# A change to a kernel

A Trainium2 kernel in Tile for eight cores. Each change is traced through the code before it is run; then its result is given, and at the end why.

## The inputs

From the reference program:

~~~python
D_MODEL = 1024
BATCH = 1
SEQ = 256
DEPTH = 2
ATTN_HEAD_DIM = 64
ATTN_GROUPS = ((128, 1), (512, 4), (2048, 16))
ATTN_HEADS_PER_GROUP = 4
ATTN_HEADS = ATTN_HEADS_PER_GROUP * len(ATTN_GROUPS)
ATTN_WIDTH = ATTN_HEADS * ATTN_HEAD_DIM
ATTN_OUT_WIDTH = ATTN_HEADS_PER_GROUP * ATTN_HEAD_DIM
BAND_BLOCK = 128
CONV_WIDTH = 3 * D_MODEL // 4
CONV_K = 3
HGRN_HEAD_DIM = 128
HGRN_WIDTH = 3 * D_MODEL // 4
HGRN_HEADS = HGRN_WIDTH // HGRN_HEAD_DIM
HGRN_CHUNK = 64
LB_FLOOR = 1e-30
N_BRANCHES = 3
SPLIT_SIZES = (ATTN_WIDTH,) * 3 + (CONV_WIDTH,) * 3 + (HGRN_WIDTH,) * 4 + (D_MODEL,) * N_BRANCHES
IN_COLS = sum(SPLIT_SIZES)
D_FF_DENSE = 2816
N_EXPERTS = 8
TOP_K = 2
D_FF_EXPERT = 3584
N_DENSE = (DEPTH + 1) // 2
N_MOE = DEPTH // 2
RMS_EPS = 1e-6
NEG_BIG = -1e30
kernel_name = "hybrid_dilated_attn_shortconv_hgrn2_moe"
_drawn_inputs = setup_float32
def setup_float32(seed: int = 0) -> dict:
    key = jax.random.key(0)
    ks = jax.random.split(key, 22)
    f32 = jnp.float32
    def nrm(k, shape, fan_in):
        return jax.random.normal(k, shape, f32) * (fan_in ** -0.5)
    def gain(k, shape):
        return 1.0 + 0.1 * jax.random.normal(k, shape, f32)
    return {
        "x": jax.random.normal(ks[0], (BATCH, SEQ, D_MODEL), f32),
        "attn_norm": gain(ks[1], (DEPTH, D_MODEL)),
        "ffn_norm": gain(ks[2], (DEPTH, D_MODEL)),
        "w_in": nrm(ks[3], (DEPTH, D_MODEL, IN_COLS), D_MODEL),
        "q_norm": gain(ks[4], (DEPTH, ATTN_HEAD_DIM)),
        "k_norm": gain(ks[5], (DEPTH, ATTN_HEAD_DIM)),
        "conv_w": nrm(ks[6], (DEPTH, CONV_K, CONV_WIDTH), CONV_K),
        "hgrn_lower_bounds": 0.5 * jax.random.normal(ks[7], (DEPTH, HGRN_WIDTH), f32),
        "hgrn_out_norm": gain(ks[8], (DEPTH, HGRN_HEAD_DIM)),
        "w_proj_a": nrm(ks[9], (DEPTH, ATTN_OUT_WIDTH, D_MODEL), ATTN_OUT_WIDTH),
        "w_proj_b": nrm(ks[10], (DEPTH, CONV_WIDTH, D_MODEL), CONV_WIDTH),
        "w_proj_c": nrm(ks[11], (DEPTH, HGRN_WIDTH, D_MODEL), HGRN_WIDTH),
        "w_out": nrm(ks[12], (DEPTH, D_MODEL, D_MODEL), D_MODEL),
        "dense_w1": nrm(ks[13], (N_DENSE, D_MODEL, D_FF_DENSE), D_MODEL),
        "dense_w3": nrm(ks[14], (N_DENSE, D_MODEL, D_FF_DENSE), D_MODEL),
        "dense_w2": nrm(ks[15], (N_DENSE, D_FF_DENSE, D_MODEL), D_FF_DENSE),
        "router_w": nrm(ks[16], (N_MOE, D_MODEL, N_EXPERTS), D_MODEL),
        "moe_w1": nrm(ks[17], (N_MOE, N_EXPERTS, D_MODEL, D_FF_EXPERT), D_MODEL),
        "moe_w3": nrm(ks[18], (N_MOE, N_EXPERTS, D_MODEL, D_FF_EXPERT), D_MODEL),
        "moe_w2": nrm(ks[19], (N_MOE, N_EXPERTS, D_FF_EXPERT, D_MODEL), D_FF_EXPERT),
    }
def setup_float32(seed=0):
    import zlib
    import numpy as np
    out = dict(_drawn_inputs(seed))
    spreads = {}
    factors = {'k_norm': 2.928, 'hgrn_lower_bounds': 3.389}
    for name, (base, spread) in spreads.items():
        noise = np.random.default_rng([zlib.crc32(name.encode()), seed]).standard_normal(out[name].shape)
        drawn = base * np.exp(spread * noise) if base else spread * noise
        out[name] = __import__('jax').numpy.asarray(drawn.astype(out[name].dtype))
    for name, factor in factors.items():
        out[name] = (out[name] * factor).astype(out[name].dtype)
    return out
def setup_inputs():
    return {k: jnp.asarray(v).astype(jnp.bfloat16) for k, v in setup_float32(0).items()}
~~~

## The kernel

This version passes the check below. Parts that the changes do not touch are left out, as marked.

~~~python
import numpy as np
import ml_dtypes
import concourse.bass as bass
from concourse import mybir
BF = mybir.dt.bfloat16
F32 = mybir.dt.float32
I32 = mybir.dt.int32
F16 = mybir.dt.float16
ALU = mybir.AluOpType
ACT = mybir.ActivationFunctionType
AX = mybir.AxisListType
EPS = 1e-6
LEVELS = (64, 32, 16, 8, 4, 2, 1)
CAP = 96
MOE_BUFS = 7
AHEAD = 1200 << 10
LN_SHIFT = float(2.0 ** 40)
BIG = 43.0
LN_OFF = float(40.0 * np.log(2.0))
GROUP = [list(range(8))]
AXES = ("core_a", "core_b", "hbm")
def input_shard_spec():
# ... lines 23 to 34 left out
def _hgrn_constants():
    p = np.arange(128)[:, None]
    c = np.arange(128)[None, :]
    m, mask = [], []
    for h in LEVELS:
        r = c // (2 * h) * 2 * h + h - 1
        m.append(np.where(c <= r, (p > c) & (p <= r), (p > r) & (p <= c)))
        blk = np.repeat(np.arange(128 // (2 * h)), h)
        mask.append((p // (2 * h) == blk) & (p % (2 * h) < h))
    iota = np.tile(np.arange(3 * CAP), (128, 1))
    return (
        np.concatenate(m + [p > c, p <= c, iota], axis=1).astype(np.float16),
        np.concatenate([np.eye(128), p < c] + mask, axis=1).astype(np.float32),
    )
def _attention_bias():
    t = np.arange(256)[:, None]
    s = np.arange(256)[None, :]
    out = []
    for window, d in ((128, 1), (512, 4), (2048, 16)):
        ok = (s <= t) & ((t - s) % d == 0) & ((t - s) // d <= window // d)
        out.append(np.where(ok, 0.0, -1e30))
    b = np.stack(out, axis=1).astype(np.float32)
    return b.reshape(2, 128, 768)
def kernel(tc, ins, outs):
    nc = tc.nc
# ... lines 60 to 66 left out
    with es:
        ent = es.enter_context
        cst = ent(tc.sbuf_pool(name="cst", bufs=1))
        wts = ent(tc.sbuf_pool(name="wts", bufs=1))
        moe = ent(tc.sbuf_pool(name="moe", bufs=MOE_BUFS))
        wk = ent(tc.sbuf_pool(name="wk", bufs=1))
        psh = ent(tc.psum_pool(name="psh", bufs=3))
        psa = ent(tc.psum_pool(name="psa", bufs=3))
        psc = ent(tc.psum_pool(name="psc", bufs=2))
        def bank(chain="h", dt=F32):
            pool = {"h": psh, "a": psa, "c": psc}[chain]
            n = 512 if dt == F32 else 1024
            return pool.tile([128, n], dt, name="b" + chain, tag="b" + chain)
        mm = nc.tensor.matmul
        V, S, P = nc.vector, nc.scalar, nc.gpsimd
        def after(inst, earlier):
            tc.add_manual_dep(inst.ins, earlier.ins.name, mybir.DependencyInfo(mybir.DependencyClass.NoSync, mybir.DependencyReason.DATA), reason="order")
            return inst
        xin = wk.tile([128, 2, 1024], BF, name="xin", tag="t0")
        xv = ins["x"][0].rearrange("(a p) f -> p a f", p=128)
        for a in range(2):
            nc.sync.dma_start(out=xin[:, a, :], in_=xv[:, a, :])
        pid = nc.sync.partition_id()
        head = pid % 6
        slot = pid // 2
        qhalf = pid % 2
        vpid = nc.vector.partition_id()
        small = ent(nc.allow_non_contiguous_dma(reason="small parameter vectors"))
        bulk = []
        def load(out, in_):
            d = nc.sync.dma_start(out=out, in_=in_)
            n = 2 * int(np.prod(out.shape))
            if out.shape[-1] < 256:
                n *= 2
            if bulk:
                after(d, bulk[-1][0])
            behind = n
            for earlier, m in reversed(bulk):
                behind += m
                if behind > AHEAD:
                    tc.add_manual_dep(d.ins, earlier.ins.name, mybir.DependencyInfo(mybir.DependencyClass.Sync, mybir.DependencyReason.DATA), reason="pace")
                    break
            bulk.append((d, n))
            return d
        def halves(out, in_):
            n = out.shape[1] // 2
            load(out[:, 0:n], in_[:, 0:n])
            load(out[:, n:], in_[:, n:])
        W = {}
        def load_proj(l):
            w = ins["w_in"][l].rearrange("(k p) f -> p k f", p=128)
            hg = wts.tile([128, 8, 4, 128], BF, name="w_hg", tag="w_hg")
            for j in range(3):
                halves(hg[:, :, j, :], w[:, :, bass.ds(4608 + j * 768 + head * 128, 128)])
            if l == 0:
                load(hf[:, 0:1152], c_f16[:, 0:1152])
            at = wts.tile([128, 8, 3, 3, 64], BF, name="w_at", tag="w_at")
            for j in (1, 2, 0):
                for g in range(3):
                    load(at[:, :, j, g, :], w[:, :, bass.ds(j * 768 + g * 256 + slot * 64, 64)])
            if l == 0:
                for i in range(2):
                    load(cw_b[:, 3 * i:3 * i + 3], ins["conv_w"][i].rearrange("j c -> c j")[bass.ds(pid * 96, 96), :])
                load(hb[:, 128:704], c_b16[:, 128:704])
                load(abias[:], c_bias[:, :, :].rearrange("h t s -> (h t) s")[bass.ds(qhalf * 128, 128), :])
            cv = wts.tile([128, 8, 3, 96], BF, name="w_cv", tag="w_cv")
            for j in range(3):
                load(cv[:, :, j, :], w[:, :, bass.ds(2304 + j * 768 + pid * 96, 96)])
            halves(hg[:, :, 3, :], w[:, :, bass.ds(6912 + head * 128, 128)])
            W[l] = (hg, at, cv)
        def load_gates(l):
            w = ins["w_in"][l].rearrange("(k p) f -> p k f", p=128)
            gt = wts.tile([128, 8, 3, 128], BF, name="w_gt", tag="w_gt")
            for j in range(3):
                halves(gt[:, :, j, :], w[:, :, bass.ds(7680 + j * 1024 + pid * 128, 128)])
            W[l] += (gt,)
        def load_merge(l):
            wpa = wts.tile([64, 4, 128], BF, name="wpa", tag="wpa")
            load(wpa[:], ins["w_proj_a"][l].rearrange("(h e) f -> e h f", e=64))
            wpb = wts.tile([128, 6, 128], BF, name="wpb", tag="wpb")
            load(wpb[:].rearrange("p k f -> p (k f)"), ins["w_proj_b"][l].rearrange("(p k) f -> p (k f)", k=6))
            wpc = wts.tile([128, 6, 128], BF, name="wpc", tag="wpc")
            load(wpc[:], ins["w_proj_c"][l].rearrange("(k p) f -> p k f", p=128))
            wo = wts.tile([128, 8, 128], BF, name="wo", tag="wo")
            load(wo[:].rearrange("p k f -> p (k f)"), ins["w_out"][l].rearrange("(p k) f -> p (k f)", k=8))
            W[l] += (wpa, wpb, wpc, wo)
        ones = cst.tile([128, 128], BF, name="ones")
        nc.vector.memset(ones[:], 1.0)
        ones4 = cst.tile([128, 512], BF, name="ones4")
        nc.vector.memset(ones4[:], 1.0)
        def warm(n, src=None, chain="c"):
            b = bank(chain)
            src = ones[:] if src is None else src
            for _ in range(n):
                mm(b[:, 0:256], src, ones4[0:src.shape[0], 0:256], start=True, stop=True, skip_group_check=True)
        warm(18)
        hb = cst.tile([128, hb_np.shape[1]], BF, name="hb")
        ident, trib, MASK = hb[:, 0:128], hb[:, 128:256], hb[:, 256:704]
        hf = cst.tile([128, hf_np.shape[1]], F16, name="hf")
        M_KQ, M_GT, M_LE, iota = hf[:, 0:896], hf[:, 896:1024], hf[:, 1024:1152], hf[:, 1152:1152 + 3 * CAP]
        gr = cst.tile([32, 128], BF, name="gr")
        nc.scalar.dma_start(out=gr[0:16, :], in_=ins["attn_norm"].rearrange("l (k p) -> (l k) p", p=128))
        nc.scalar.dma_start(out=gr[16:32, :], in_=ins["ffn_norm"].rearrange("l (k p) -> (l k) p", p=128))
        nc.scalar.dma_start(out=hb[:, 0:128], in_=c_b16[:, 0:128])
        S.preload_act_table_set("natural_log_exp_and_others")
        og_b = cst.tile([128, 2], BF, name="og_b")
        qkg = cst.tile([64, 4], BF, name="qkg")
        for l in range(2):
            nc.gpsimd.dma_start(out=qkg[:, l:l + 1], in_=ins["q_norm"][l].rearrange("(p o) -> p o", o=1))
            nc.gpsimd.dma_start(out=qkg[:, 2 + l:3 + l], in_=ins["k_norm"][l].rearrange("(p o) -> p o", o=1))
            nc.gpsimd.dma_start(out=og_b[:, l:l + 1], in_=ins["hgrn_out_norm"][l].rearrange("(p o) -> p o", o=1))
        abias = cst.tile([128, 768], BF, name="abias")
        cw_b = cst.tile([96, 6], BF, name="cw_b")
        load_proj(0)
        lbb = cst.tile([128, 2, 128], BF, name="lbb")
        for l in range(2):
            load(lbb[:, l, :], ins["hgrn_lower_bounds"][l:l + 1, bass.ds(head * 128, 128)].broadcast_to([128, 128]))
        gf = cst.tile([128, 4, 8], F32, name="gf")
        tb = bank("c", BF)
        nc.tensor.transpose(tb[:, 0:32], gr[:], ident[0:32, 0:32])
        V.tensor_copy(gf[:].rearrange("p l k -> p (l k)"), tb[:, 0:32])
        gown = cst.tile([128, 4], F32, name="gown")
        qks = cst.tile([64, 2], F32, name="qks")
        nc.vector.scalar_tensor_tensor(out=qks[:], in0=qkg[:, 0:2], scalar=0.125, in1=qkg[:, 2:4], op0=ALU.mult, op1=ALU.mult)
        ogn = cst.tile([128, 2], F32, name="ogn")
        V.tensor_scalar(out=ogn[:], in0=og_b[:], scalar1=-1.0, scalar2=None, op0=ALU.mult)
        cw = cst.tile([96, 6], F32, name="cw")
        nc.vector.tensor_copy(cw[:], cw_b[:])
        taps = cst.tile([96, 6, 96], BF, name="taps")
        def diagonals(l):
            for j in range(3 * l, 3 * l + 3):
                P.tensor_scalar(out=taps[:, j, :], in0=ident[0:96, 0:96], scalar1=cw[:, j:j + 1], scalar2=None, op0=ALU.mult)
        diagonals(0)
        eps_t = cst.tile([128, 1], F32, name="eps_t")
        nc.vector.memset(eps_t[:], EPS)
        onesf = cst.tile([128, 128], F32, name="onesf")
        P.memset(onesf[:], 1.0)
        identf = cst.tile([128, 128], F32, name="identf")
        P.tensor_copy(identf[:], ident)
        def softplus(out, in_):
            S.activation(out=out, in_=in_, func=ACT.Exp)
            return S.activation(out=out, in_=out, func=ACT.Ln, bias=1.0)
        def sigmoid_neg(out, in_):
            V.tensor_scalar(out=out, in0=in_, scalar1=BIG, scalar2=None, op0=ALU.min)
            softplus(out, out)
            return S.activation(out=out, in_=out, func=ACT.Exp, scale=-1.0)
        def flat(n, name):
            return moe.tile([128, n], BF, name=name, tag=name[:4])
        def load_dense():
            w1 = flat(4096, "mw13_1")[:, 0:2816].rearrange("p (k f) -> p k f", k=8)
            w3 = flat(4096, "mw13_2")[:, 0:2816].rearrange("p (k f) -> p k f", k=8)
            halves(w1, ins["dense_w1"][0].rearrange("(k p) f -> p k f", p=128))
            halves(w3, ins["dense_w3"][0].rearrange("(k p) f -> p k f", p=128))
            w2 = [flat(2048, "mw2x_1").rearrange("p (k f) -> p k f", k=2), flat(2048, "mw2x_2")]
            halves(w2[0], ins["dense_w2"][0][0:256, :].rearrange("(k p) f -> p k f", p=128))
            load(w2[1][0:96, 0:1024], ins["dense_w2"][0][256:352, :])
            W["dense"] = (w1, w3, [w2[0][:, 0, :], w2[0][:, 1, :], w2[1][:, 0:1024]])
        rwo = cst.tile([128, 8], BF, name="rwo")
        zeros = cst.tile([128, 128], BF, name="zeros")
        P.memset(zeros[:], 0.0)
        G = 14
        def load_moe(g, start=None, tiles=None):
            put = start or (lambda out, in_: halves(out, in_))
            w13, w2 = tiles or (flat(4096, "mw13"), flat(2048, "mw2x"))
            w13 = w13[:, 0:4096].rearrange("p (c k f) -> p c k f", c=2, k=8)
            w2 = w2[:, 0:2048].rearrange("p (k f) -> p k f", k=2)
            cs = bass.ds(256 * g, 256)
            put(out=w13[:, 0], in_=ins["moe_w1"][0, 0].rearrange("(k p) f -> p k f", p=128)[:, :, cs])
            put(out=w13[:, 1], in_=ins["moe_w3"][0, 0].rearrange("(k p) f -> p k f", p=128)[:, :, cs])
            put(out=w2, in_=ins["moe_w2"][0, 0][cs, :].rearrange("(k p) f -> p k f", p=128))
            return w13[:, 0], w13[:, 1], w2
        @contextlib.contextmanager
        def exchanges(dsts):
            with tc.collective(replica_groups=GROUP, shared_outs=[d[:] for d in dsts], sems=len(dsts)) as cc:
                sems, incs = list(cc.sems), {}
                def start(i, src, **how):
                    incs[i] = cc.remote_dma_broadcast_einops(dsts[i][:], src, remote_sem=sems[i], **(how or {"repeat": "R p f -> S p R f"}))
                def land(i):
                    cc.wait_inc(sems[i], incs[i], acquire=[dsts[i][:]])
                def send(i, src, **how):
                    start(i, src, **how)
                    land(i)
                yield start, land, send, cc.rebase
        load_merge(0)
        load_gates(0)
        load(hf[:, 1152:], c_f16[:, 1152:])
        load_dense()
        ss = wk.tile([128, 2], F32, name="ss", tag="ss")
        for a in range(2):
            junk = wk.tile([128, 1024], BF, name="junk", tag="ec")
            S.activation(out=junk[:], in_=xin[:, a, :], func=ACT.Square, accum_out=ss[:, a:a + 1])
        xg = wk.tile([128, 8, 256], BF, name="xg", tag="xg", bufs=2)
        tbs = [bank("h", BF), bank("a", BF)]
        for a in range(2):
# ... lines 261 to 263 left out
        for k in range(8):
            src = tbs[k // 4][:, (k % 4) * 256:(k % 4) * 256 + 256]
            if k % 2:
                S.activation(out=xg[:, k, 0:256], in_=src, func=ACT.Copy, scale=gf[:, 0, k:k + 1])
            else:
                V.tensor_scalar(out=xg[:, k, 0:256], in0=src, scalar1=gf[:, 0, k:k + 1], scalar2=None, op0=ALU.mult)
        xsb = wk.tile([128, 2, 128], BF, name="xsb", tag="xb")
        V.tensor_copy(xsb[:], xin[:, :, bass.ds(vpid * 128, 128)])
        V.tensor_copy(gown[:], gf[:, :, bass.ds(vpid, 1)].rearrange("p l o -> p (l o)"))
        xs = wk.tile([128, 256], F32, name="xs", tag="xs", bufs=2)
        def own_slice():
            b = bank("c", BF)
            for a in range(2):
                nc.tensor.transpose(b[:, a * 128:a * 128 + 128], xsb[:, a, :], ident)
            V.tensor_copy(xs[:], b[:, 0:256])
            return xs, times_gain(xs, 2)
        def rms(ss):
            r = wk.tile([128, 2], F32, name="rcol", tag="rcol")
            S.activation(out=r[:], in_=ss[:], func=ACT.Ln, scale=1.0 / 1024, bias=eps_t[:])
            S.activation(out=r[:], in_=r[:], func=ACT.Exp, scale=-0.5)
            return r
        def gathered(st):
            ss = wk.tile([128, 2], F32, name="ss", tag="ss")
            V.tensor_reduce(out=ss[:], in_=st[:].rearrange("p r (h a) -> p a r h", a=2), axis=AX.XY, op=ALU.add)
            return rms(ss)
        def spread(rcol, on=None):
            dr = wk.tile([128, 2, 128], F32, name="dr", tag="dr")
            rb = bank("c")
            for a in range(2):
                (on or P).tensor_scalar(out=dr[:, a, :], in0=ident, scalar1=rcol[:, a:a + 1], scalar2=None, op0=ALU.mult)
                mm(rb[:, a * 128:a * 128 + 128], onesf[:], dr[:, a, :], start=True, stop=True, skip_group_check=True)
            rrow = wk.tile([128, 256], F32, name="rrow", tag="rrow")
            S.activation(out=rrow[:], in_=rb[:, 0:256], func=ACT.Copy)
            return rrow[:]
        def mixer(l, xg, xs, rcol, gi):
            hg, at, cv, wpa, wpb, wpc, wo, gt = W[l]
            sig = wk.tile([128, 2, 256], F32, name="sig", tag="sig")
            sf = wk.tile([128, 2, 256], F32, name="sf", tag="sf")
            qs = wk.tile([128, 2, 128], BF, name="qs", tag="qs")
            vv = wk.tile([128, 2, 128], BF, name="vv", tag="vv")
            pbs = []
            for a in range(2):
                pb = bank("h")
                for k in range(8):
                    mm(pb[:, 0:384], xg[:, k, a * 128:a * 128 + 128], hg[:, k, 0:3, :], start=k == 0, stop=k == 7)
                pbs.append(pb)
            if l == 0:
                warm(16)
            rneg = wk.tile([128, 2], F32, name="rneg", tag="rneg")
            V.tensor_scalar(out=rneg[:], in0=rcol[:], scalar1=-1.0, scalar2=None, op0=ALU.mult)
            rkv = wk.tile([128, 3, 1], F32, name="rkv", tag="rkv")
            V.tensor_copy(rkv[:, 0:2, 0], rcol[:])
            V.tensor_copy(rkv[:, 2, :], rcol[:, bass.ds(vqh, 1)])
            apb = []
            for a in range(3):
                pb = bank("a")
                for k in range(8):
                    if a < 2:
                        mm(pb[:, 0:384], xg[:, k, a * 128:a * 128 + 128], at[:, k, 1:3, :, :], start=k == 0, stop=k == 7)
                    else:
                        mm(pb[:, 0:192], xg[:, k, bass.ds(tqh * 128, 128)], at[:, k, 0, :, :], start=k == 0, stop=k == 7)
                apb.append(pb)
# ... lines 326 to 333 left out
            lh = wk.tile([128, 2, 128], F16, name="lh", tag="lh")
# ... lines 335 to 341 left out
            kb = wk.tile([128, 2, 128], BF, name="kb", tag="kb")
            V.tensor_scalar(out=kb[:], in0=f, scalar1=-1.0, scalar2=1.0, op0=ALU.mult, op1=ALU.add)
            rrow = spread(rcol)
            r2 = wk.tile([96, 256], F32, name="r2", tag="dr")
            P.tensor_tensor(out=r2[:], in0=rrow[0:96], in1=rrow[0:96], op=ALU.mult)
            r2row = r2[:]
            def gate(n, lo, lhs):
                pb = bank("c")
                for j in range(n):
# ... lines 351 to 367 left out
            gm = wk.tile([128, 256], F32, name="gm", tag="gm")
            sg = wk.tile([128, 4, 256], F32, name="sg", tag="sg")
            def hgrn_gate():
                gate(1, 0, lambda j: hg[:, :, 3, :])
                P.tensor_tensor(out=gm[:], in0=gm[:], in1=sg[:, 0, :], op=ALU.mult)
            if l:
                hgrn_gate()
            va = wk.tile([128, 2, 3, 64], BF, name="va", tag="va")
            sqa = wk.tile([128, 3, 3, 64], F32, name="sqa", tag="sqa")
            rq = wk.tile([128, 3, 3], F32, name="rq", tag="rq")
# ... lines 378 to 387 left out
            nrm = wk.tile([128, 9, 64], BF, name="nrm", tag="nrm")
            for a, pb in enumerate(apb):
                V.tensor_tensor(out=nrm[:, a * 3:a * 3 + 3, :], in0=pb[:, 0:192].rearrange("p (g e) -> p g e", g=3), in1=rq[:, a, :].unsqueeze(2).broadcast_to([128, 3, 64]), op=ALU.mult)
            kT = wk.tile([64, 3, 2, 128], BF, name="kT", tag="kT")
            qT = wk.tile([64, 3, 128], BF, name="qT", tag="qT")
# ... lines 393 to 403 left out
            mx = wk.tile([128, 2], F32, name="mx", tag="mx")
# ... lines 405 to 413 left out
            nmax = wk.tile([128, 1], F32, name="nmax", tag="nmax")
            V.tensor_scalar(out=nmax[:], in0=mx[:, 0:1], scalar1=mx[:, 1:2], scalar2=-1.0, op0=ALU.max, op1=ALU.mult)
            pr = wk.tile([128, 768], BF, name="pr", tag="pr")
            dd = wk.tile([128, 2], F32, name="dd", tag="dd")
# ... lines 418 to 420 left out
            den = wk.tile([128, 1], F32, name="den", tag="den")
            V.tensor_tensor(out=den[:], in0=dd[:, 0:1], in1=dd[:, 1:2], op=ALU.add)
            V.reciprocal(out=den[:], in_=den[:])
            dg = wk.tile([128, 128], BF, name="dg", tag="dg")
            V.tensor_scalar(out=dg[:], in0=ident, scalar1=den[:], scalar2=None, op0=ALU.mult)
            pT = wk.tile([128, 768], BF, name="pT", tag="pT")
            for lo, hi in ((0, 4), (4, 6)):
# ... lines 428 to 430 left out
                if lo == 0:
                    S.activation(out=pT[:, 0:512], in_=pt[:], func=ACT.Copy)
                else:
                    S.activation(out=pT[:, 512:768], in_=pt[:, 0:256], func=ACT.Copy)
            ob = bank("a")
            for j in range(6):
                mm(ob[0:64, 0:128], va[:, j % 2, j // 2, :], pT[:, j * 128:j * 128 + 128], start=j == 0, stop=j == 5)
            ma = wk.tile([64, 128], BF, name="ma", tag="ma")
# ... lines 439 to 441 left out
            QE = wk.tile([128, 2, 7, 128], BF, name="QE", tag="QE")
            KE = wk.tile([128, 2, 7, 128], BF, name="KE", tag="KE")
            kqT = wk.tile([128, 2, 2, 128], BF, name="kqT", tag="kqT")
            lT = wk.tile([128, 2, 128], BF, name="lT", tag="lT")
            for a in range(2):
                E = wk.tile([128, 8, 128], BF, name="E", tag="E", bufs=2)
                for part in range(2):
                    d = bank("h")
                    n = 512 if part == 0 else 384
                    mm(d[:, 0:n], lh[:, a, :], M_KQ[:, part * 512:part * 512 + n], start=True, stop=True, skip_group_check=True)
                    if part:
                        mm(d[:, 384:512], lh[:, a, :], M_LE if a else M_GT, start=True, stop=True, skip_group_check=True)
                    S.activation(out=E[:, part * 4:part * 4 + 4, :].rearrange("p j t -> p (j t)"), in_=d[:], func=ACT.Exp, scale=-1.0)
                g3 = bank("h")
                mm(g3[:, 0:128], kb[:, a, :], ident, start=True, stop=True, skip_group_check=True)
                mm(g3[:, 128:256], qs[:, a, :], ident, start=True, stop=True, skip_group_check=True)
                S.activation(out=kqT[:, a, :, :].rearrange("p c t -> p (c t)"), in_=g3[:, 0:256], func=ACT.Copy)
                V.tensor_tensor(out=KE[:, a, :, :], in0=E[:, 0:7, :], in1=kqT[:, a, 0:1, :].broadcast_to([128, 7, 128]), op=ALU.mult)
                V.tensor_tensor(out=QE[:, a, :, :], in0=E[:, 0:7, :], in1=kqT[:, a, 1:2, :].broadcast_to([128, 7, 128]), op=ALU.mult)
                P.tensor_tensor(out=lT[:, a, :], in0=kqT[:, a, a, :], in1=E[:, 7, :], op=ALU.mult)
            sc = wk.tile([128, 2, 576], BF, name="sc", tag="sc")
            scL = wk.tile([128, 128], BF, name="scL", tag="scL")
            for a in range(2):
# ... lines 465 to 471 left out
                if a == 1:
                    mm(s2[:, 128:256], lT[:, 0, :], lT[:, 1, :], start=True, stop=True, skip_group_check=True)
                    S.activation(out=scL[:], in_=s2[:, 128:256], func=ACT.Copy)
            oT = bank()
            for a in range(2):
# ... lines 477 to 483 left out
            sqo = wk.tile([128, 256], BF, name="sqo", tag="sqo")
            S.activation(out=sqo[:], in_=oT[:, 0:256], func=ACT.Square)
            so = bank("h")
            mm(so[:, 0:256], ones[:], sqo[:], start=True, stop=True)
            rn = wk.tile([128, 256], F32, name="rn", tag="rn")
            S.activation(out=rn[:], in_=so[:, 0:256], func=ACT.Ln, scale=1.0 / 128, bias=eps_t[:])
            S.activation(out=rn[:], in_=rn[:], func=ACT.Exp, scale=-0.5)
            V.scalar_tensor_tensor(out=rn[:], in0=oT[:, 0:256], scalar=ogn[:, l:l + 1], in1=rn[:], op0=ALU.mult, op1=ALU.mult)
            mc = wk.tile([128, 256], BF, name="mc", tag="mc")
            V.tensor_tensor(out=mc[:], in0=gm[:], in1=rn[:], op=ALU.mult)
            c1, c2 = bank("c"), bank("c")
            for j, o in ((0, c1[0:96, 0:256]), (2, c1[0:96, 256:512]), (1, c2[0:96, 0:256])):
                for k in range(8):
                    mm(o, cv[:, k, j, :], xg[:, k, 0:256], start=k == 0, stop=k == 7, skip_group_check=True)
            xb = wk.tile([96, 2, 256], F32, name="xbb", tag="xc")
            S.activation(out=xb[:, 0, :], in_=c1[0:96, 0:256], func=ACT.Copy)
            S.activation(out=xb[:, 1, :], in_=c2[0:96, 0:256], func=ACT.Copy)
            P.tensor_tensor(out=xb[:, 0, :], in0=xb[:, 0, :], in1=r2row, op=ALU.mult)
            P.tensor_tensor(out=xb[:, 1, :], in0=xb[:, 1, :], in1=rrow[0:96], op=ALU.mult)
            u = wk.tile([96, 258], BF, name="uc", tag="u")
            P.memset(u[:, 0:2], 0.0)
            V.tensor_tensor(out=u[:, 2:258], in0=c1[0:96, 256:512], in1=xb[:, 0, :], op=ALU.mult)
            for j in range(3):
                mm(c2[0:96, 256:512], taps[:, 3 * l + j, :], u[:, 2 - j:258 - j], start=j == 0, stop=j == 2, skip_group_check=True)
            mb = wk.tile([96, 256], BF, name="mb", tag="mb")
            V.tensor_tensor(out=mb[:], in0=c2[0:96, 256:512], in1=xb[:, 1, :], op=ALU.mult)
            if l:
                load_more(0)
            eb = wk.tile([128, 6, 256], BF, name="eb", tag="eb")
            ec = wk.tile([128, 8, 256], BF, name="ec", tag="ec")
            ea = wk.tile([64, 8, 128], BF, name="ea", tag="ea")
            em = wk.tile([128, 8, 256], BF, name="em", tag="t0")
            xn = slices_of_x(36 if l else 4)
            with exchanges([eb, ea, ec, em, *xn]) as (start, land, send, _):
                start(0, mb[:], repeat="R (p j) t -> S (R p) j t", sizes={"j": 6})
                start(1, ma[:])
                start(2, mc[:])
                for n in range(3):
                    land(n)
                return merge(l, xg, xs, gi, rrow, gate, sg, eb, ea, ec, em, xn, start, land, send)
        def merge(l, xg, xs, gi, rrow, gate, sg, eb, ea, ec, em, xn, start, land, send):
            hg, at, cv, wpa, wpb, wpc, wo, gt = W[l]
            gate(2, 1, lambda j: gt[:, :, j, :])
            gate(1, 3, lambda j: gt[:, :, 2, :])
            if l:
                load_more(1)
            warm(12)
            if l == 0:
                xs = own_slice()
            mg = wk.tile([128, 3, 256], F32, name="mg", tag="xc")
            def branch(i, pairs):
                y = bank("ahc"[i])
                for n, (w, e) in enumerate(pairs):
                    mm(y[:, 0:256], w, e, start=n == 0, stop=n == len(pairs) - 1)
                V.tensor_tensor(out=mg[:, i, :], in0=y[:, 0:256], in1=sg[:, 1 + i, :], op=ALU.mult)
            branch(1, [(wpb[:, r, :], eb[:, r, :]) for r in range(6)])
            branch(0, [(wpa[:, h, :], ea[:, 2 * h:2 * h + 2, :].rearrange("p r t -> p (r t)")) for h in range(4)])
            warm(6)
            V.tensor_tensor(out=mg[:, 0, :], in0=mg[:, 0, :], in1=mg[:, 1, :], op=ALU.add)
            branch(2, [(wpc[:, r, :], ec[:, r, :]) for r in range(6)])
            mgb = wk.tile([128, 256], BF, name="mgb", tag="mgb")
            V.tensor_tensor(out=mgb[:], in0=mg[:, 0, :], in1=mg[:, 2, :], op=ALU.add)
            send(3, mgb[:], repeat="R (p j) t -> S (R p) j t", sizes={"j": 8})
            warm(16, mgb[:, 0:128])
            xd = bank("c")
            for r in range(8):
                mm(xd[:, 0:256], wo[:, r, :], em[:, r, :], start=r == 0, stop=r == 7)
            return residual(xs, xd[:, 0:256], gi, xn, lambda i, xb: start(4 + i, xb), lambda i: land(4 + i), l == 1)
        marks = []
        def slices_of_x(n):
            return wk.tile([128, 8, 256], BF, name="xg", tag="xg", bufs=2), wk.tile([128, 8, n], BF, name="st", tag="st")
        def residual(xs, delta, gi, dst, start, land, route=False):
            xg, st = dst
            xb = wk.tile([128, 256], BF, name="xb", tag="xb")
            gained = V.scalar_tensor_tensor(out=xb[:], in0=delta, scalar=gown[:, gi:gi + 1], in1=xs[1][:], op0=ALU.mult, op1=ALU.add)
            xn = wk.tile([128, 256], F32, name="xs", tag="xs", bufs=2)
            marks.append(after(V.tensor_tensor(out=xn[:], in0=delta, in1=xs[0][:], op=ALU.add), gained))
            warm(5)
            if route:
                xt = wk.tile([128, 256], BF, name="xt", tag="mgb")
                tb = bank("a", BF)
                for a in range(2):
                    nc.tensor.transpose(tb[:, a * 128:a * 128 + 128], xb[:, a * 128:a * 128 + 128], ident)
                V.tensor_copy(xt[:], tb[:, 0:256])
            else:
                start(0, xb[:])
            sq = wk.tile([128, 256], BF, name="sq", tag="sqo")
            S.activation(out=sq[:], in_=xn[:], func=ACT.Square)
            n = 18 if route else 2
            sb = bank("a")
            for a in range(2):
                cols = slice(a * 128, a * 128 + 128)
                if route:
                    mm(sb[:, 2 + 8 * a:10 + 8 * a], xb[:, cols], rwo[:], start=True, stop=True, skip_group_check=True)
                mm(sb[:, a:a + 1], sq[:, cols], ones[:, 0:1], start=True, stop=True, skip_group_check=True)
            so = wk.tile([128, 2 * n], BF, name="so", tag="so")
            V.tensor_copy(so[:, 0:n], sb[:, 0:n])
            V.tensor_tensor(out=so[:, n:], in0=sb[:, 0:n], in1=so[:, 0:n], op=ALU.subtract)
            start(1, so[:])
            if route:
                start(0, xt[:])
                land(1)
                return xg, xn, st, lambda: land(0)
            land(0)
            land(1)
            warm(16, xb[:, 128:256])
            return xg, (xn, times_gain(xn, gi + 2 if gi < 2 else gi - 1)), gathered(st)
        def times_gain(xn, gi):
            x = wk.tile([128, 256], F32, name="xsg", tag="xsg")
            P.tensor_scalar(out=x[:], in0=xn[:], scalar1=gown[:, gi:gi + 1], scalar2=None, op0=ALU.mult)
            return x
        def dense(xg, xs, rcol, gi):
            ey = wk.tile([128, 8, 256], BF, name="ey", tag="ec")
            xn = slices_of_x(4)
            with exchanges([ey, *xn]) as (start, land, send, _):
                return dense_body(xg, xs, rcol, gi, ey, xn, start, land, send)
        def dense_body(xg, xs, rcol, gi, ey, xn, start, land, send):
            w1, w3, w2 = W["dense"]
            rrow = spread(rcol, V)
            act = wk.tile([128, 3, 256], BF, name="act", tag="pr")
            for j in range(3):
                n = 128 if j < 2 else 96
                pb = bank("c" if j == 1 else "h")
                for c, w in ((0, w1), (1, w3)):
                    for k in range(8):
                        mm(pb[0:n, c * 256:c * 256 + 256], w[:, k, j * 128:j * 128 + n], xg[:, k, 0:256], start=k == 0, stop=k == 7, skip_group_check=True)
                h = wk.tile([128, 2, 256], F32, name="h13", tag="E", bufs=2)
# ... lines 611 to 613 left out
            my = wk.tile([128, 8, 256], BF, name="my", tag="sg")
            after(S.preload_act_table_set("natural_log_exp_and_others"), silu)
            for c in range(4):
                pb = bank("hahc"[c])
                for d in range(2):
                    for j in range(3):
                        n = 128 if j < 2 else 96
                        dd = c * 2 + d
                        mm(pb[:, d * 256:d * 256 + 256], w2[j][0:n, dd * 128:dd * 128 + 128], act[0:n, j, :], start=j == 0, stop=j == 2, skip_group_check=True)
                dst = my[:, c * 2:c * 2 + 2, :].rearrange("p d t -> p (d t)")
                if c % 2 == 0:
                    V.tensor_copy(dst, pb[:])
                else:
                    S.activation(out=dst, in_=pb[:], func=ACT.Copy)
            send(0, my[:], rearrange="R p S f -> S p R f")
            warm(14, my[:, 7, 0:128])
            xd = bank("c")
            for r in range(8):
                mm(xd[:, 0:256], ident, ey[:, r, :], start=r == 0, stop=r == 7)
            return residual(xs, xd[:, 0:256], gi, xn, lambda i, xb: start(1 + i, xb), lambda i: land(1 + i))
        vqh = vpid % 2
        tqh = nc.tensor.partition_id() % 2
        state = mixer(0, xg, None, rms(ss), 2)
        state = dense(*state, 1)
        load_proj(1)
        load(rwo[:], ins["router_w"][0][bass.ds(pid * 128, 128), :])
        mw = [load_moe(g) for g in range(3)]
        load_merge(1)
        load_gates(1)
        mw += [load_moe(g) for g in range(3, MOE_BUFS)]
        def load_more(part):
            def over(tag, n):
                return wts.tile([128, n], BF, name=tag + "_m", tag=tag)
            if part == 0:
                mw.append(load_moe(MOE_BUFS, tiles=(over("w_hg", 4096), over("w_cv", 2304))))
                return
            mw.append(load_moe(MOE_BUFS + 1, tiles=(over("w_at", 4608), over("w_gt", 3072))))
            mw.extend(load_moe(g) for g in range(MOE_BUFS + 2, G))
        lbv = cst.tile([128, 128], F32, name="lbv")
        oml = cst.tile([128, 128], F32, name="oml")
        after(V.tensor_tensor(out=lbv[:], in0=lbb[:, 0, :], in1=lbb[:, 1, :], op=ALU.subtract), marks[-1])
        diagonals(1)
        sigmoid_neg(lbv[:], lbv[:])
        V.tensor_scalar(out=oml[:], in0=lbv[:], scalar1=-1.0, scalar2=1.0, op0=ALU.mult, op1=ALU.add)
        V.tensor_scalar(out=lbv[:], in0=lbv[:], scalar1=1e-30, scalar2=None, op0=ALU.max)
        xg, xs, st, land_x = mixer(1, *state, 3)
        def cleared(chain, stop=False):
            y = [bank(chain), bank(chain)]
            for b in y:
                mm(b[:, :], zeros[:], ones4[:], start=True, stop=stop, skip_group_check=True)
            return y
        yt = cleared("c")
        warm(12, chain="a")
        ls = wk.tile([128, 18], F32, name="ls")
        V.tensor_reduce(out=ls[:], in_=st[:].rearrange("p r (h c) -> p c r h", h=2), axis=AX.XY, op=ALU.add)
        lo = ls[:, 2:18].rearrange("p (a e) -> p a e", a=2)
        rcol = rms(ls[:, 0:2])
        top = wk.tile([128, 2, 8], F32, name="top")
        for a in range(2):
            V.max(out=top[:, a, :], in_=lo[:, a, :])
        selb = wk.tile([128, 2, 8], BF, name="selb")
        V.tensor_tensor(out=selb[:], in0=lo, in1=top[:, :, 1:2].broadcast_to([128, 2, 8]), op=ALU.is_ge)
        pb = bank("h")
# ... lines 677 to 681 left out
        own = wk.tile([128, 2, 2, 1], F32, name="own")
        V.tensor_tensor(out=own[:, 1], in0=selb[:, :, bass.ds(vpid, 1)], in1=rcol[:].unsqueeze(2), op=ALU.mult)
        pos = wk.tile([128, 3, 8], F32, name="pos")
        V.tensor_copy(pos[:].rearrange("p a e -> p (a e)"), pb[:, 0:24])
        V.tensor_copy(own[:, 0], pos[:, 0:2, bass.ds(vpid, 1)])
        def dispatch(places):
            pm = wk.tile([128, 2, CAP], BF, name="pm", tag="pm")
            for a in range(2):
                V.tensor_scalar(out=pm[:, a, :], in0=places, scalar1=own[:, 0, a, :], scalar2=own[:, 1, a, :], op0=ALU.is_equal, op1=ALU.mult)
            hgT = wk.tile([128, 8, CAP], BF, name="hgT", tag="pT")
            for c in range(2):
                b = bank("h")
                for d in range(4):
                    for a in range(2):
                        dd = c * 4 + d
                        mm(b[:, d * CAP:d * CAP + CAP], xg[:, dd, a * 128:a * 128 + 128], pm[:, a, :], start=a == 0, stop=a == 1, skip_group_check=True)
                dst = hgT[:, c * 4:c * 4 + 4, :].rearrange("p d t -> p (d t)")
                if c:
                    S.activation(out=dst, in_=b[:, 0:4 * CAP], func=ACT.Copy)
                else:
                    done = V.tensor_copy(dst, b[:, 0:4 * CAP])
            return hgT, done
        def hidden(hgT, w1, w3):
            hb = bank("h")
            for c, w in ((0, w1), (1, w3)):
                for j in range(2):
                    o = hb[:, (2 * c + j) * CAP:(2 * c + j) * CAP + CAP]
                    for k in range(8):
                        mm(o, w[:, k, j * 128:j * 128 + 128], hgT[:, k, :], start=k == 0, stop=k == 7, skip_group_check=True)
            si = wk.tile([128, 2 * CAP], F32, name="si", tag="si", bufs=2)
            S.activation(out=si[:], in_=hb[:, 0:2 * CAP], func=ACT.Silu)
            act = wk.tile([128, 2, CAP], BF, name="ea_act", tag="ea_act", bufs=3)
            V.tensor_tensor(out=act[:].rearrange("p j t -> p (j t)"), in0=hb[:, 2 * CAP:4 * CAP], in1=si[:], op=ALU.mult)
            return act
        def second(yo, act, w2, last=False):
            for j in range(2):
                for c in range(2):
                    mm(yo[c][0:CAP, :], act[:, j, :], w2[:, j, c * 512:c * 512 + 512], start=False, stop=last and j == 1, skip_group_check=True)
        def second_t(yt, act, w2, last=False):
            for j in range(2):
                for d in range(8):
                    mm(yt[d // 4][:, d % 4 * CAP:d % 4 * CAP + CAP], w2[:, j, d * 128:d * 128 + 128], act[:, j, :], start=False, stop=last and j == 1 and d % 4 == 3, skip_group_check=True)
        def slots_out(yo):
            yb = wk.tile([CAP, 1024], BF, name="yb", tag="u")
            V.tensor_copy(yb[:, 0:512], yo[0][0:CAP, :])
            S.activation(out=yb[:, 512:1024], in_=yo[1][0:CAP, :], func=ACT.Copy)
            return yb
        def first_pass(between):
            acts = []
            for g in range(G):
# ... lines 732 to 734 left out
                if g == G - 1:
                    ytb = wk.tile([128, 8, CAP], BF, name="ytb", tag="kT")
# ... lines 737 to 747 left out
        ex = wk.tile([128, 2, 9], F32, name="ex")
        V.tensor_tensor(out=ex[:, :, 0:8], in0=lo, in1=top[:, :, 0:1].broadcast_to([128, 2, 8]), op=ALU.subtract)
        V.tensor_tensor(out=ex[:, :, 8:9], in0=top[:, :, 1:2], in1=top[:, :, 0:1], op=ALU.subtract)
        V.tensor_tensor(out=ex[:], in0=ex[:], in1=rcol[:].unsqueeze(2).broadcast_to([128, 2, 9]), op=ALU.mult)
        last_exp = S.activation(out=ex[:], in_=ex[:], func=ACT.Exp)
        after(S.preload_act_table_set("silu_and_others"), last_exp)
        dn = wk.tile([128, 2, 1], F32, name="dn")
        V.tensor_scalar(out=dn[:], in0=ex[:, :, 8:9], scalar1=1.0, scalar2=None, op0=ALU.add)
        V.reciprocal(out=dn[:], in_=dn[:])
        comb = wk.tile([128, 2, 8], F32, name="comb")
        V.tensor_tensor(out=comb[:], in0=ex[:, :, 0:8], in1=selb[:], op=ALU.mult)
        V.tensor_tensor(out=comb[:], in0=comb[:], in1=dn[:].broadcast_to([128, 2, 8]), op=ALU.mult)
        cmax = wk.tile([1, 1], F32, name="cmax")
        V.tensor_reduce(out=cmax[:], in_=pos[0:1, 2, :], axis=AX.X, op=ALU.max)
        cnt = wk.tile([1, 1], I32, name="cnt")
        V.tensor_copy(cnt[:], cmax[:])
        pgT = wk.tile([CAP, 8, 256], BF, name="pgT", tag="sg")
        def gated(e2):
            tb = bank("a", BF)
            for e in (e2, e2 + 1):
                pg = wk.tile([128, 2, CAP], BF, name="pg", tag="pg", bufs=2)
                for a in range(2):
                    place = V.tensor_scalar(out=pg[:, a, :], in0=iota[:, 0:CAP], scalar1=pos[:, a, e:e + 1], scalar2=comb[:, a, e:e + 1], op0=ALU.is_equal, op1=ALU.mult)
                    if e == 0:
                        after(place, hgT_done)
                    o = (e - e2) * 256 + a * 128
                    nc.tensor.transpose(tb[0:CAP, o:o + 128], pg[:, a, :], ident)
            V.tensor_copy(pgT[:, e2:e2 + 2, :].rearrange("p e t -> p (e t)"), tb[0:CAP, 0:512])
        xt = wk.tile([128, 256], F32, name="xt", tag="rrow")
        def own_tokens():
            b = bank("a")
            for a in range(2):
                mm(b[:, a * 128:a * 128 + 128], xs[:, a * 128:a * 128 + 128], identf[:], start=True, stop=True, skip_group_check=True)
            V.tensor_copy(xt[:], b[:, 0:256])
        def between(g):
            if 2 <= g < 6:
                gated(2 * g - 4)
            if g == 7:
                own_tokens()
        yb = first_pass(between)
        n = nc.values_load(cnt[0:1, 0:1], min_val=0, max_val=256)
        ry = wk.tile([CAP, 8, 128], BF, name="ry", tag="eb")
        rx = wk.tile([128, 8, 2, 128], BF, name="rx", tag="xg", bufs=2)
        eo = wk.tile([128, 8, 256], BF, name="eo", tag="ec")
# ... lines 792 to 794 left out
        with tc.If(n > CAP):
            ym = wk.tile([128, 2, 1024], BF, name="ym", tag="xc")
            V.memset(ym[:], 0.0)
            gx = wk.tile([128, 2, 1], F32, name="gx")
            V.tensor_copy(gx[:], comb[:, :, bass.ds(vpid, 1)])
            with tc.For_i(1, 3, 1) as i:
# ... lines 801 to 807 left out
                px = wk.tile([128, 2, CAP], BF, name="px", tag="pg", bufs=2)
# ... lines 809 to 812 left out
                pxT = wk.tile([CAP, 256], BF, name="pxT", tag="pm")
# ... lines 814 to 828 left out
        fo = wk.tile([128, 256], BF, name="fo")
# ... lines 830 to 832 left out
        V.tensor_tensor(out=fo[:], in0=fb[:, 0:256], in1=xt[:], op=ALU.add)
        send(2, fo[:])
        oo = wk.tile([128, 2, 8, 128], BF, name="oo", tag="t0")
# ... lines 836 to 842 left out
~~~

## The check

Each version is built for the chip and then run in the instruction-level simulator with its race detector on. The run must end, and the outputs must be finite and agree with the reference within bounds. A version can fail by a data race, a semaphore race, a deadlock, NaN or inf, wrong values, a read of memory that it has not written, or a refusal by the build. The simulator fills memory that was never written with NaN and refuses most reads of bytes that still belong to an earlier tile. Tile gives a tile its slot at its first write; tiles of one tag take their slots in the order in which the code first writes them, while other ready work may be reordered; a deadlock over slots is found when the kernel is built.

## Change 1, to the kernel above

~~~diff
--- before.py
+++ after.py
@@ -93,21 +93,30 @@
         vpid = nc.vector.partition_id()
         small = ent(nc.allow_non_contiguous_dma(reason="small parameter vectors"))
         bulk = []
+        waiting = []
         def load(out, in_):
-            d = nc.sync.dma_start(out=out, in_=in_)
-            n = 2 * int(np.prod(out.shape))
-            if out.shape[-1] < 256:
-                n *= 2
-            if bulk:
-                after(d, bulk[-1][0])
-            behind = n
-            for earlier, m in reversed(bulk):
-                behind += m
-                if behind > AHEAD:
-                    tc.add_manual_dep(d.ins, earlier.ins.name, mybir.DependencyInfo(mybir.DependencyClass.Sync, mybir.DependencyReason.DATA), reason="pace")
-                    break
-            bulk.append((d, n))
-            return d
+            waiting.append((out, in_))
+        def flow(n=None, gate=None):
+            n = len(waiting) if n is None else n if n >= 0 else len(waiting) + n
+            for out, in_ in [waiting.pop(0) for _ in range(n)]:
+                d = nc.sync.dma_start(out=out, in_=in_)
+                n = 2 * int(np.prod(out.shape))
+                if out.shape[-1] < 256:
+                    n *= 2
+                if bulk:
+                    after(d, bulk[-1][0])
+                if gate is not None:
+                    behind_of(d, gate)
+                    gate = None
+                behind = n
+                for earlier, m in reversed(bulk):
+                    behind += m
+                    if behind > AHEAD:
+                        behind_of(d, earlier)
+                        break
+                bulk.append((d, n))
+        def behind_of(d, earlier):
+            tc.add_manual_dep(d.ins, earlier.ins.name, mybir.DependencyInfo(mybir.DependencyClass.Sync, mybir.DependencyReason.DATA), reason="pace")
         def halves(out, in_):
             n = out.shape[1] // 2
             load(out[:, 0:n], in_[:, 0:n])
@@ -181,6 +190,7 @@
         lbb = cst.tile([128, 2, 128], BF, name="lbb")
         for l in range(2):
             load(lbb[:, l, :], ins["hgrn_lower_bounds"][l:l + 1, bass.ds(head * 128, 128)].broadcast_to([128, 128]))
+        flow()
         gf = cst.tile([128, 4, 8], F32, name="gf")
         tb = bank("c", BF)
         nc.tensor.transpose(tb[:, 0:32], gr[:], ident[0:32, 0:32])
@@ -251,6 +261,7 @@
         load_gates(0)
         load(hf[:, 1152:], c_f16[:, 1152:])
         load_dense()
+        flow(-3)
         ss = wk.tile([128, 2], F32, name="ss", tag="ss")
         for a in range(2):
             junk = wk.tile([128, 1024], BF, name="junk", tag="ec")
@@ -490,7 +501,7 @@
             S.activation(out=rn[:], in_=rn[:], func=ACT.Exp, scale=-0.5)
             V.scalar_tensor_tensor(out=rn[:], in0=oT[:, 0:256], scalar=ogn[:, l:l + 1], in1=rn[:], op0=ALU.mult, op1=ALU.mult)
             mc = wk.tile([128, 256], BF, name="mc", tag="mc")
-            V.tensor_tensor(out=mc[:], in0=gm[:], in1=rn[:], op=ALU.mult)
+            mc_done = V.tensor_tensor(out=mc[:], in0=gm[:], in1=rn[:], op=ALU.mult)
             c1, c2 = bank("c"), bank("c")
             for j, o in ((0, c1[0:96, 0:256]), (2, c1[0:96, 256:512]), (1, c2[0:96, 0:256])):
                 for k in range(8):
@@ -509,6 +520,10 @@
             V.tensor_tensor(out=mb[:], in0=c2[0:96, 256:512], in1=xb[:, 1, :], op=ALU.mult)
             if l:
                 load_more(0)
+            if l == 0:
+                load_proj(1)
+                load(rwo[:], ins["router_w"][0][bass.ds(pid * 128, 128), :])
+                mw.extend(load_moe(g) for g in range(3))
             eb = wk.tile([128, 6, 256], BF, name="eb", tag="eb")
             ec = wk.tile([128, 8, 256], BF, name="ec", tag="ec")
             ea = wk.tile([64, 8, 128], BF, name="ea", tag="ea")
@@ -518,6 +533,7 @@
                 start(0, mb[:], repeat="R (p j) t -> S (R p) j t", sizes={"j": 6})
                 start(1, ma[:])
                 start(2, mc[:])
+                flow((5, 4)[l], mc_done)
                 for n in range(3):
                     land(n)
                 return merge(l, xg, xs, gi, rrow, gate, sg, eb, ea, ec, em, xn, start, land, send)
@@ -542,14 +558,19 @@
             V.tensor_tensor(out=mg[:, 0, :], in0=mg[:, 0, :], in1=mg[:, 1, :], op=ALU.add)
             branch(2, [(wpc[:, r, :], ec[:, r, :]) for r in range(6)])
             mgb = wk.tile([128, 256], BF, name="mgb", tag="mgb")
-            V.tensor_tensor(out=mgb[:], in0=mg[:, 0, :], in1=mg[:, 2, :], op=ALU.add)
+            mgb_done = V.tensor_tensor(out=mgb[:], in0=mg[:, 0, :], in1=mg[:, 2, :], op=ALU.add)
+            flow((3, 3)[l], mgb_done)
             send(3, mgb[:], repeat="R (p j) t -> S (R p) j t", sizes={"j": 8})
             warm(16, mgb[:, 0:128])
             xd = bank("c")
             for r in range(8):
                 mm(xd[:, 0:256], wo[:, r, :], em[:, r, :], start=r == 0, stop=r == 7)
+            if l == 0:
+                load_merge(1)
+                load_gates(1)
+                mw.extend(load_moe(g) for g in range(3, 5))
             return residual(xs, xd[:, 0:256], gi, xn, lambda i, xb: start(4 + i, xb), lambda i: land(4 + i), l == 1)
-        marks = []
+        marks, mw = [], []
         def slices_of_x(n):
             return wk.tile([128, 8, 256], BF, name="xg", tag="xg", bufs=2), wk.tile([128, 8, n], BF, name="st", tag="st")
         def residual(xs, delta, gi, dst, start, land, route=False):
@@ -578,7 +599,8 @@
                 mm(sb[:, a:a + 1], sq[:, cols], ones[:, 0:1], start=True, stop=True, skip_group_check=True)
             so = wk.tile([128, 2 * n], BF, name="so", tag="so")
             V.tensor_copy(so[:, 0:n], sb[:, 0:n])
-            V.tensor_tensor(out=so[:, n:], in0=sb[:, 0:n], in1=so[:, 0:n], op=ALU.subtract)
+            so_done = V.tensor_tensor(out=so[:, n:], in0=sb[:, 0:n], in1=so[:, 0:n], op=ALU.subtract)
+            flow({2: 15, 1: 27, 3: None}[gi], so_done)
             start(1, so[:])
             if route:
                 start(0, xt[:])
@@ -624,7 +646,8 @@
                 if c % 2 == 0:
                     V.tensor_copy(dst, pb[:])
                 else:
-                    S.activation(out=dst, in_=pb[:], func=ACT.Copy)
+                    my_done = S.activation(out=dst, in_=pb[:], func=ACT.Copy)
+            flow(4, my_done)
             send(0, my[:], rearrange="R p S f -> S p R f")
             warm(14, my[:, 7, 0:128])
             xd = bank("c")
@@ -635,12 +658,7 @@
         tqh = nc.tensor.partition_id() % 2
         state = mixer(0, xg, None, rms(ss), 2)
         state = dense(*state, 1)
-        load_proj(1)
-        load(rwo[:], ins["router_w"][0][bass.ds(pid * 128, 128), :])
-        mw = [load_moe(g) for g in range(3)]
-        load_merge(1)
-        load_gates(1)
-        mw += [load_moe(g) for g in range(3, MOE_BUFS)]
+        mw += [load_moe(g) for g in range(5, MOE_BUFS)]
         def load_more(part):
             def over(tag, n):
                 return wts.tile([128, n], BF, name=tag + "_m", tag=tag)
~~~

### Trace

1. Hunks in order.
 - `load` only appends to `waiting`. `flow(n, gate)` pops entries in FIFO order and issues the DMAs on sync with the old order and pace deps, plus a Sync dep on `gate` for the first one.
 - `flow()` is added after the `lbb` loads, and `flow(-3)` after `load_dense()`.
 - In `mixer`, `mc_done` is named. For l == 0, `load_proj(1)`, `rwo` and `load_moe` 0..2 are queued before the exchange. `flow((5, 4)[l], mc_done)` follows the three starts.
 - In `merge`, `flow((3, 3)[l], mgb_done)` is added. For l == 0, `load_merge(1)`, `load_gates(1)` and `load_moe` 3, 4 are queued.
 - `mw` is created beside `marks`.
 - `residual` gets `flow({2: 15, 1: 27, 3: None}[gi], so_done)`, and `dense_body` gets `flow(4, my_done)`.
 - The old block after `dense` shrinks to `load_moe` 5, 6. Tags touched: w_hg, w_at, w_cv, w_gt, wpa, wpb, wpc, wo, mw13, mw2x.

2. Mechanics of `flow`. The list `[waiting.pop(0) for _ in range(n)]` is built whole before the loop body rebinds `n` to a byte count, so the rebinding cannot change the trip count. `gate = None` after the first DMA leaves the later ones gated through `after(d, bulk[-1][0])`, which orders them on the same sync queue: a wait on the first holds issue of the rest. `behind_of` is defined after `flow` but before any call. `load` used to return `d`; no printed caller uses that value.

3. Is anything read before its deferred write up to the first layer? Between `load_proj(0)` and `flow()` only `lbb` loads are queued. `ident`, `gr` and `qkg` come from direct `dma_start` calls on other queues. `cw_b`, `abias`, `hf[:, 0:1152]` and `hb[:, 128:704]` all go in the first `flow()`, ahead of `V.tensor_copy`'s counterpart `nc.vector.tensor_copy(cw[:], cw_b[:])`. That closes the setup.

4. `flow(-3)`. The queue holds `load_merge(0)` 4, `load_gates(0)` 6, the iota part of `hf` 1, and `load_dense` 2+2+2+1 = 7, total 18. `len(waiting) + n` gives 15: merge, gates, iota, w1, w3. The three left are the dense w2 pieces.

5. Layer 0 count. `load_proj(1)` adds 6 (hg j 0..2) + 9 (at) + 3 (cv) + 2 (hg j = 3) = 20; `rwo` adds 1; three `load_moe` add 6 each, 18. The queue is 3 + 39 = 42.
 - `flow(5)` takes the three dense w2 loads and hg j = 0: 37 left.
 - `flow(3)` takes hg j = 1 and half of j = 2: 34 left.
 - The end of `merge` adds 4 + 6 + 12 = 22: 56.
 - `residual` with gi = 2 takes 15: 1 + 9 + 3 + 2, exactly the rest of the projection: 41 left.
 Every dense w2 piece is traced before `dense_body` reads `W["dense"]`, and all of w_hg, w_at, w_cv before `mixer(1, ...)`.

6. Do those early writes hit slots whose layer-0 tile is still to be read? `w_hg`, bufs=1: its reads are the `pbs` loop and `hgrn_gate`. The layer-0 call of `hgrn_gate` is in left-out lines, but `mc` reads `gm`, so gm's producer is traced before `mc_done`. `at` is read in the `apb` loop, `cv` in the c1/c2 loop; both precede the queueing. `merge` unpacks `W[0]` but uses only gt, wpa, wpb, wpc and wo. Tile gives the new tile its slot at its first write, after the old accessors are released, so early issue waits instead of overwriting.

7. Dense and the second layer.
 - `flow(4, my_done)` takes rwo and three pieces of g = 0: 37 left.
 - gi = 1 takes 27: 3 + 12 + 4 (merge) + 6 (gates) + 2 of g = 3: 10 left.
 So wpa, wpb, wpc, wo and gt of layer 1 are written before `mixer(1, ...)` is traced, and `rwo` before the route matmul. Their layer-0 readers, the branches, the `wo` loop and the gates, all stand before `load_merge(1)`. The left-out lines of dense_body do not alter these counts.

8. Last stretch. `load_moe` 5, 6 bring 22. `load_more(0)` adds 6: 28. `flow(4, mc_done)` finishes g = 3: 24. `load_more(1)` adds 6 + 30: 60. `flow(3, mgb_done)` leaves 57, and `flow(None)` empties it. No printed default `load` stands after that. The overflow path is partly left out; `load_moe` has a `start` argument for such a caller, but its use there is not visible.

9. Slots of the moe pool, 7 per tag. Dense takes 2, g 0..4 the other five, g 5 and 6 the dense slots. FIFO keeps the first-write order for mw13 and mw2x alike. g 5 and 6 are issued in layer 1 after all dense reads. `over("w_hg", 4096)` and `over("w_cv", 2304)` are queued after the last hg and cv reads of layer 1; w_at and w_gt after the gates. Sizes equal the old tiles, so space is unchanged.

10. Can g 9..13 deadlock? They are traced in `residual` before `start(1, so[:])` and need slots of g 0.., which are freed by `first_pass`, which needs that exchange. If a needed send had to wait for such a DMA, there would be a deadlock. A slot is only handed out once the earlier tile's release is schedulable, so these loads stay behind while the ready `start` proceeds; tracing order does not fix their place. The loads ahead of them (g 4..8) need only slots whose readers are already traced earlier. The NoSync chain binds loads to loads only, never a send to a load.

11. Do the gates form a cycle? `mc_done`, `mgb_done`, `so_done` and `my_done` are each traced before the DMAs they hold. Their inputs need loads flowed earlier: mgb of layer 1 needs wpa, wpb and wpc, all out in the gi = 1 flow; `so` needs rwo and wo, likewise out. Every edge points backwards. `my_done` is bound at c = 1 and 3, so it names the last copy. Each is a real Vector or Scalar instruction with `.ins`, like `silu` and `last_exp`.

12. Names and deps: `marks, mw = [], []` runs before `mixer(0, ...)` is called, and `mw` order stays 0..6, then 7, 8 and on. A Sync dep replaces no data dependency, since DMA-to-matmul tracking still comes from the tiles; issue order on sync is not used as completion.

13. Weighing: the riskiest access is the early layer-1 write of `w_hg` during the layer-0 exchange, closed by `mc` reading `gm` ahead of `flow((5, 4)[l], mc_done)`. The counts 15, 5, 3, 15, 4, 27, 4, 3 and None all cover their readers. The remaining doubt is a late default `load` in left-out lines and the scheduling of step 10. The forecast is a pass.

Verdict before the run: it passes the check (chance of passing: 86 in 100).

### Result

The version passed the check.

## Why change 1 passed

A near version read memory that it had not written, or went out of bounds:

~~~text
concourse.bass_interp.WorkerFailure: Worker process crashed during simulation: 1 (exit code 1), 2 (exit code 1), 3 (exit code 1), 4 (exit code 1), 5 (exit code 1), 6 (exit code 1), 7 (exit code 1), 8 (exit code 1)
Worker 1 raised RuntimeError: Attempt to read data for sbuf tensor cw_b_161 (id: 15) accessed memory that's uninitialized
(The other workers' errors are in this exception's `raised`, and on stderr.)
~~~

From that version to this one:

~~~diff
--- before.py
+++ after.py
@@ -191,4 +191,5 @@
         for l in range(2):
             load(lbb[:, l, :], ins["hgrn_lower_bounds"][l:l + 1, bass.ds(head * 128, 128)].broadcast_to([128, 128]))
+        flow()
         gf = cst.tile([128, 4, 8], F32, name="gf")
         tb = bank("c", BF)
~~~

The change turns `load` into `waiting.append((out, in_))`, so the write of a tile exists for Tile only where a `flow` issues it. Tile derives write-before-read dependencies in the order of the code, so every `flow` has to stand before the first line that reads what it loads. This is the rule that decides the case, and it comes from the code and the near run.

The weakest place is the setup. `load_proj(0)` queues `cw_b`, and `nc.vector.tensor_copy(cw[:], cw_b[:])` reads it a few lines after the `lbb` loads. The line between them is `flow()`, which issues all 27 queued loads (25 of `load_proj(0)`, 2 of `lbb`).

The near version lacks only that line. Its first issue is `flow(-3)`, far below the copy. The copy then has no earlier writer to wait for, and the message says so: "sbuf tensor cw_b_161 ... accessed memory that's uninitialized". In the kernel before the change the immediate `nc.sync.dma_start` in `load` gave the same protection.

The later counts hold too. 15, 5, 3 and 15 issue every dense and layer-1 projection piece before its reader; 4 and 27 issue `rwo`, the layer-1 merge weights and the gates before `mixer(1, *state, 3)`; 4, 3 and `None` empty the list.

On a chip. No chip run of this version is shown, and a pass in the simulator leaves that open.

The trace in hindsight. The forecast was right. Step 3 decided it: it asked whether a deferred load is read before it is issued and closed the question for `cw_b` with the first `flow()`, exactly the line whose removal failed. Steps 4, 5, 7 and 8 recount correctly: 18, 42, 56, 41, 37, 10, 22, 60 and 57. 

Step 10 rested on a guess about scheduling, that the g 9..13 loads "stay behind" the ready send; the pass settles that no deadlock arose in this build. Step 6 rested on the left-out layer-0 call of `hgrn_gate`. Step 8 left the overflow path open; whether the run took that arm is not shown.

To carry over. When a load is changed from issuing a DMA to queueing it for a later flush, find for each tile the first line that reads it and check that a flush covering its entry stands before that line, small parameter tiles such as `cw_b` included.
